# A change to a kernel

A Trainium2 kernel in raw Bass. Each change is traced through the code before it is run; then its result is given, and at the end why.

## The inputs

From the reference program:

~~~python
D_MODEL = 1024
BATCH = 1
SEQ = 256
DEPTH = 2
HEAD_DIM = 64
N_HEADS_A = 4
N_HEADS_B = 4
N_HEADS_C = 4
N_HEADS_D = 4
N_KV_D = 2
DIFF_DIM = HEAD_DIM // 2
IDX_HEADS = 8
IDX_DIM = 64
TOPK_MAX = 256
WINDOW = 128
BLOCK = 128
D_FF = 4 * D_MODEL
D_PLE = 256
ROPE_THETA = 10000.0
EPS = 1e-6
NEG_INF = -1e30
MIX_WIDTH = (N_HEADS_A + N_HEADS_B + N_HEADS_C + N_HEADS_D) * HEAD_DIM
SPLIT_WIDTHS = (
    N_HEADS_A * HEAD_DIM, N_HEADS_A * HEAD_DIM, N_HEADS_A * HEAD_DIM,
    IDX_HEADS * IDX_DIM, IDX_DIM, IDX_HEADS,
    N_HEADS_B * HEAD_DIM, N_HEADS_B * HEAD_DIM, N_HEADS_B * HEAD_DIM,
    N_HEADS_B,
    N_HEADS_C * HEAD_DIM, N_HEADS_C * HEAD_DIM, N_HEADS_C * HEAD_DIM,
    N_HEADS_D * HEAD_DIM, N_KV_D * HEAD_DIM, N_KV_D * HEAD_DIM,
)
D_IN = sum(SPLIT_WIDTHS)
D_MIX = D_MODEL
A_DIM = D_MIX // 4
A_GROUPS = 4
A_CHUNK = 128
B_HEAD_DIM = 128
B_DIM = D_MIX // 2
B_HEADS = B_DIM // B_HEAD_DIM
B_CONV = 4
B_CHUNK = 64
C_HEAD_DIM = 64
C_QBLOCK = 128
def setup_inputs(seed=0):
    out = dict(first_inputs(seed))
    for name, value in second_inputs(seed + 1).items():
        if name != "x":
            out[name + "_2"] = value
    return out
def setup_inputs(seed=0):
    import zlib
    import numpy as np
    out = dict(_drawn_inputs(seed))
    spreads = {}
    factors = {'lambda_q2': 3.304,
     'a_ln_g_2': 25.028,
     'a_ln_b_2': 28.665,
     'a_bs_2': 7.547,
     'b_norm_g_2': 14.982}
    for name, (base, spread) in spreads.items():
        noise = np.random.default_rng([zlib.crc32(name.encode()), seed]).standard_normal(out[name].shape)
        drawn = base * np.exp(spread * noise) if base else spread * noise
        out[name] = __import__('jax').numpy.asarray(drawn.astype(out[name].dtype))
    for name, factor in factors.items():
        out[name] = (out[name] * factor).astype(out[name].dtype)
    return out
~~~

## The kernel

This version passes the check below. Parts that the changes do not touch are left out, as marked.

~~~python
import math
from contextlib import ExitStack
import numpy as np
import concourse.bass as bass
from concourse import mybir
F32 = mybir.dt.float32
F32R = mybir.dt.float32r
I32 = mybir.dt.int32
U32 = mybir.dt.uint32
ALU = mybir.AluOpType
ACT = mybir.ActivationFunctionType
AX_X = mybir.AxisListType.X
P = 128
D = 1024
S = 256
NTB = S // P
KT = D // P
DEPTH = 2
# ... lines 19 to 36 left out
FT2 = FF2 // P
CH2 = 256
NCH2 = FF2 // CH2
NE = 8
N_TAPS = DEPTH * 4 * 12
ALPHA = (2.0 * DEPTH) ** 0.25
# ... lines 43 to 46 left out
HALF = FF2 // 2
# ... lines 48 to 50 left out
CT_N = 2 * NE + 2
PIECES = [(0, 512), (512, 512), (1024, HALF - 1024)]
DVE_AHEAD = 3
# ... lines 54 to 74 left out
    for tb in range(NTB):
# ... lines 76 to 104 left out
        self.sem, self.made, self.seen = sem, 0, {}
# ... lines 106 to 108 left out
def build(nc, at, n_const, const_d, w, out_d):
    ctx = ExitStack()
    def sb(name, shape, dt=F32):
        return ctx.enter_context(nc.sbuf_tensor(name, shape, dt))
    def sig(name):
        return Signal(ctx.enter_context(nc.semaphore(name)))
    def parts_at(name, base, o, shape):
        return nc.alloc_sbuf_tensor_at(name, shape, F32R, offset=base + 4 * o)
    def padded_to(n):
        at_ = (nc.sbuf_base + 31) // 32 * 32
        if at_ % n:
            sb(f"gap_at_{at_}", [P, -at_ % n // 4])
# ... lines 121 to 124 left out
    ring = sb("ring", [P, R, SLOT])
    ring_lo = parts_at("ring_lo", ring_base, 0, [P, R, SLOT])
    ring_hi = sb("ring_hi", [P, H, SLOT], F32R)
    xTh_base = padded_to(LINE)
    xT = sb("xT", [P, 2, KT, S], F32R)
    xTl_base = xTh_base + 4 * KT * S
    xTh, xTl = xT[:, 0], xT[:, 1]
    X = sb("X", [P, NTB, D])
    XN = sb("XN", [P, NTB, D])
    VEC = sb("VEC", [P, 2, D])
    ARENA_N = 17472
    arena_base = padded_to(LINE)
    ARENA = sb("ARENA", [P, ARENA_N])
    AT_ = sb("AT_", [P, 8, P])
    RW = sb("RW", [P, KT, NE])
    RWS = sb("RWS", [P, KT, 2 * NE], F32R)
    RWh, RWl = RWS[:, :, 0:NE], RWS[:, :, NE:]
    C = sb("C", [P, n_const])
    COLS = sb("COLS", [P, N_TAPS + 8])
    SM = sb("SM", [P, 900])
    POS = sb("POS", [P, NTB], I32)
    IDX = sb("IDX", [P, NTB, 8], U32)
# ... lines 147 to 153 stand in the diff
    def c(name):
        o, n = at[name]
        return C[:, o:o + n]
    ident = c("ident")
    small_at = [0]
    def small(n):
        o = small_at[0]
        small_at[0] += n
        assert small_at[0] <= 900
        return SM[:, o:o + n]
    p_bf, p_sink = small(8), small(8)
    p_lam = small(256).rearrange("p (v l d) -> p v l d", v=4, l=2)
    p_sub = small(128).rearrange("p (l d) -> p l d", l=2)
    p_alog, p_dt = small(8), small(8)
    p_bn = small(256).rearrange("p (l d) -> p l d", l=2)
    ssq, ms, rstd = small(2), small(2), small(2)
    posf = small(2)
    nmx = small(8).rearrange("p (b m) -> p b m", b=2)
    rsum = small(8).rearrange("p (b m) -> p b m", b=2)
    esk = small(8).rearrange("p (b m) -> p b m", b=2)
    rinv = small(8).rearrange("p (b m) -> p b m", b=2)
    warm = small(DEPTH)
    nsink = small(4)
    lamt = small(4)
    top8 = small(8)
    gc16, kds8, eg8, bek8 = small(16), small(8), small(8), small(8)
    EGL = small(16).rearrange("p (t h c) -> p t h c", t=2, h=4)
    iws, cums = small(16).rearrange("p (t h) -> p t h", t=2), small(8).rearrange("p (t h) -> p t h", t=2)
    ea4 = small(4)
# ... lines 183 to 188 stand in the diff
    PROJ = ar(0, NTB * D_IN).rearrange("p (t n) -> p t n", t=NTB)
    o = NTB * D_IN
    QKT = ar(o, 21 * S).rearrange("p (b s) -> p b s", b=21)
# ... lines 192 to 212 left out
    LF = sb("LF", [P, NTB, 4])
    GL = sb("GL", [P, NTB, 4])
    BETA = sb("BETA", [P, NTB, 4])
    ROT = sb("ROT", [P, 384])
# ... lines 217 to 225 left out
    JUNK = ar(o - 3584, NTB * D).rearrange("p (t n) -> p t n", t=NTB)
# ... lines 227 to 232 left out
    PLR = ar(0, NTB * D).rearrange("p (t n) -> p t n", t=NTB)
# ... lines 234 to 265 left out
    ALN = sb("ALN", [P, 2, 2, 256])
    hT2h = parts_at("hT2h", arena_base, 0, [P, FT2, S])
    hT2l = parts_at("hT2l", arena_base, FT2 * S, [P, FT2, S])
    HS = ar(2 * FT2 * S, 2 * NTB * CH2).rearrange("p (b t n) -> p b t n", b=2, t=NTB)
    HB2 = ar(2 * FT2 * S + 1024, 2 * NTB * CH2).rearrange("p (b t n) -> p b t n", b=2, t=NTB)
# ... lines 271 to 276 left out
    HST = ar(2 * FT2 * S, 1024).rearrange("p (b m s) -> p b m s", b=2, m=2)
    HBT2 = ar(2 * FT2 * S + 1024, 1024).rearrange("p (b m s) -> p b m s", b=2, m=2)
    hEh = parts_at("hEh", arena_base, 0, [P, FT2, P])
    hEl = parts_at("hEl", arena_base, FT2 * P, [P, FT2, P])
    om = 2 * FT2 * P
    PmR = parts_at("Pm", arena_base, om, [P, NTB, P])
    Pm = PmR[:, :, :].bitcast(F32)
    XG = AT_[:, :, :].rearrange("p k n -> p (k n)")
    PmT = parts_at("PmT", arena_base, om + 256, [P, NTB, P])
# ... lines 286 to 291 stand in the diff
    xgTl = parts_at("xgTl", arena_base, 2 * FT2 * S + 2 * HALF, [P, KT, P])
    e_raw = nc.alloc_sbuf_tensor_at("e_raw", [P, KT, HALF], F32, offset=ring_base)
    e_lo = parts_at("e_lo", ring_base, 0, [P, KT, HALF])
    e_hi = parts_at("e_hi", ring_base, KT * HALF, [P, KT, HALF])
    RK = ar(om + 4608, NTB * CT_N).rearrange("p (t e) -> p t e", t=NTB)
    CW = ar(om + 4608 + 64, NTB * CT_N).rearrange("p (t e) -> p t e", t=NTB)
    LG = ar(om + 4608 + 192, NTB * NE).rearrange("p (t e) -> p t e", t=NTB)
    SELECTED = ar(om + 4608 + 208, 2 * NTB * NE).rearrange("p (w t e) -> p w t e", w=2, t=NTB)
    SEL, OH = SELECTED[:, 0], SELECTED[:, 1]
    TOPV = ar(om + 4608 + 240, NTB * 8).rearrange("p (t e) -> p t e", t=NTB)
    IDXF = ar(om + 4608 + 256, NTB * 8).rearrange("p (t e) -> p t e", t=NTB)
    PR = ar(om + 4608 + 272, NTB * 4).rearrange("p (t e) -> p t e", t=NTB)
# ... lines 304 to 309 stand in the diff
    c_loaded = [sig("first_tables_loaded"), sig("tables_loaded")]
    pos_loaded = sig("positions_loaded")
# ... lines 312 to 333 left out
    dstep, astep, pstep = sig("dve_step"), sig("act_step"), sig("pool_step")
# ... lines 335 to 361 left out
    m_silu, m_hb = sig("e_silu"), sig("e_hidden")
    m_tf, m_th, m_tt = sig("e_t_full"), sig("e_t_high"), sig("e_t_taken")
# ... lines 364 to 371 stand in the diff
    r_g, r_h, r_l = sig("first_gather_half"), sig("first_tokens_high"), sig("first_tokens_low")
    n_use = {"pe": 0, "dve": 0, "act": 0}
# ... lines 374 to 376 left out
    def step(eng, ins, s):
        ins.then_inc(s.sem, 1)
        s.made += 1
        eng.wait_ge(s.sem, s.made)
# ... lines 381 to 435 left out
    def _(sp):
# ... lines 437 to 458 left out
        sp.dma_start(X[:, 0, :], w["x"][0, 0:P, :]).then_inc(x_loaded[0].sem, 16)
        for n, use in enumerate(TILES):
            if n == LEAD:
                sp.dma_start(X[:, 1, :], w["x"][0, P:S, :]).then_inc(x_loaded[1].sem, 16)
# ... lines 463 to 478 left out
        def expert(i, e):
            ds = bass.ds(e, 1)
# ... lines 481 to 497 left out
        for q, (tb, cs) in enumerate([(0, slice(0, D)), (1, slice(0, D // 2)), (1, slice(D // 2, D))]):
# ... lines 499 to 502 left out
    def maps(kind, j=0):
# ... lines 504 to 512 left out
    UNITS = [(kind, j, tb) for tb in range(NTB) for kind, j in (("c", 0), ("c", 1), ("d", 0), ("b", 0), ("a", 0))]
# ... lines 514 to 550 left out
    def _(pe):
# ... lines 552 to 612 left out
        def cols_tile(slots, j, tb, width, bank, groups=range(4), product=product, dst=G):
# ... lines 614 to 619 left out
        def rows_tile(slots, m, ah, al, k0, n, tb, out, groups=range(4), product=product):
# ... lines 621 to 630 left out
        def lead(src, ready, part, banks_of, slots_per_half, tail, after_first=None, ahead=1):
# ... lines 632 to 676 left out
        def first_cols(src, ready, widths, by, times=1, by2=None, ahead=1):
# ... lines 678 to 681 left out
        def chunk_cols(width, banks, by, dst=G):
# ... lines 683 to 755 left out
        def product_tokens(src, ready, by, tail, after_first=None):
# ... lines 757 to 763 left out
        for l in range(DEPTH):
# ... lines 765 to 855 left out
            def masks(u):
                kind, j, tb = UNITS[u]
# ... lines 858 to 867 left out
            def logits(u):
                kind, j, tb = UNITS[u]
# ... lines 870 to 893 left out
            def values(u, taken=None):
                kind, j, tb = UNITS[u]
# ... lines 896 to 1078 left out
        for l in range(DEPTH):
# ... lines 1080 to 1089 left out
            for q, i in enumerate(SEQ2):
                n0, n1 = IN2_CHUNKS[i]
                b = 2 * (q % 2)
                if 1 <= i <= 3:
                    banks_free([b, b + 1])
                    out = G[:, b:b + 2, :].rearrange("p b (m s) -> p (b m) s", m=2)
                    for j in range(2):
                        sh, sl = weights()
                        wh, wl = slot_cols_of(ring_hi, sh, 512), slot_cols_of(ring_lo, sl, 512)
                        for m in range(4):
                            ms_ = slice(m * P, (m + 1) * P)
                            for k in range(4):
                                first = j == 0 and k == 0
# ... lines 1103 to 1327 left out
        token_transposes(X, 1, x_half)
# ... lines 1329 to 1344 left out
        def gather_half(bank, half):
            g4 = G[:, bank, :].rearrange("p (k j) -> p k j", k=4)
            for k in range(4):
                cs = slice((4 * half + k) * P, (4 * half + k + 1) * P)
                for tb in range(NTB):
                    last = pe.matmul(g4[:, k, :], X[:, tb, cs], Pm[:, tb, :], start=(tb == 0), stop=(tb == 1))
# ... lines 1351 to 1355 left out
            last.then_inc(m_g.sem, 1)
        def token_of_slot(bank):
# ... lines 1358 to 1369 stand in the diff
        gather_half(4, 1).then_inc(m_g.sem, 1)
        assert n_use["pe"] == U0
        def expert_pe(i, first=False):
# ... lines 1373 to 1385 left out
            def down_e(hf, c0, c1):
                hi8, lo8 = (a[:, :, :].rearrange("p u n -> p (u n)") for a in (e_hi, e_lo))
                for c_ in range(c0, c1):
                    k, h, o_ = c_ // 2, c_ % 2, 512 * c_
                    if c_ == 0 or (o_ + 511) // HALF > (o_ - 1) // HALF:
                        pe.wait_ge(w_lo.sem, i * UNITS_E + (U0 + (4 + hf) * KT + (o_ + 511) // HALF + 1))
                    kk = hf * JT + k
                    last = product(Sp[:, h, :], hEh[:, kk, :], hEl[:, kk, :], hi8[:, o_:o_ + 512], lo8[:, o_:o_ + 512],
                                   kk == 0, kk == FT2 - 1)
                    if (o_ + 512) // HALF > o_ // HALF:
                        last.then_inc(w_used.sem, 1)
            if first:
# ... lines 1398 to 1400 left out
            for j in range(4 * KT):
                if first and j == 4:
                    pe.wait_ge(m_gd.sem, 1)
                if j == 2 * KT:
                    pe.wait_ge(m_silu.sem, i * 2 + 1)
# ... lines 1406 to 1422 stand in the diff
                    hidden_e(0)
            pe.wait_ge(m_t.sem, i + 1)
# ... lines 1425 to 1432 left out
        with pe.Fori(1, NE) as i:
# ... lines 1434 to 1436 left out
        with pe.If(over > 0):
            with pe.Fori(NE, 2 * NE) as i:
                expert_pe(i)
        n_all = pe.value_load(FLAG[0:1, 1:2], min_val=NE, max_val=2 * NE)
        pe.wait_ge(m_gd.sem, n_all + 1)
        for h in range(2):
            pe.wait_ge(z_l.sem, h + 1)
            cs = slice(h * 512, (h + 1) * 512)
            for tb in range(NTB):
                pe.matmul(G[:, 2 * tb + h, :], PmT[:, tb, :], YBh[:, cs], start=True, stop=False)
                pe.matmul(G[:, 2 * tb + h, :], PmT[:, tb, :], YBl[:, cs], start=False, stop=True).then_inc(z_s.sem, 1)
    @block.scalar
    def _(act):
# ... lines 1450 to 1452 left out
        def high_parts(upto):
            while n_hi[0] < min(upto, U0):
# ... lines 1455 to 1461 left out
                nc.scalar.activation(ring_hi[:, n % H, 0:m], ring[:, n % R, 0:m], ACT.Copy).then_inc(w_hi.sem, 1)
# ... lines 1463 to 1471 left out
        def evac(dst, scale=1.0):
            t1()
            n = dst.free_size()
            nc.scalar.activation(dst, T[1][:, 0:n].rearrange("p (k s) -> p k s", k=dst.shape[1]), ACT.Copy, scale=scale).then_inc(t_taken[1].sem, 1)
        def high_evac(i, dst, bank=None):
            n_x[i] += 1
            act.wait_ge(x_full[i].sem, n_x[i])
            nc.scalar.activation(dst, (T[i] if bank is None else bank)[:, :].rearrange("p (k s) -> p k s", k=dst.shape[1]), ACT.Copy).then_inc(x_hi[i].sem, 1)
# ... lines 1480 to 1487 left out
        def mean_square(src, tb):
            nc.scalar.activation(XN[:, tb, :], src, ACT.Square, scale=D ** -0.5, accum_out=ssq[:, tb:tb + 1]).then_inc(s_ssq.sem, 1)
# ... lines 1490 to 1494 left out
        def mean_square_of_product(tb, src=G):
# ... lines 1496 to 1511 left out
        def heads_evac(dst, bank=T[0], scale=1.0):
            act.wait_ge(p_full.sem, p_full.next("act"))
            n = dst.free_size()
            nc.scalar.activation(dst, bank[:, 0:n].rearrange("p (k s) -> p k s", k=dst.shape[1]), ACT.Copy, scale=scale).then_inc(p_taken.sem, 1)
        def exps(u):
            kind, j, tb = UNITS[u]
# ... lines 1518 to 1525 left out
        def scaled_evac(tb, halves=range(2)):
            for i in halves:
                n_x[i] += 1
                act.wait_ge(x_scaled[i].sem, n_x[i])
                nc.scalar.activation(xTh[:, 4 * i:4 * i + 4, tb * P:(tb + 1) * P], scaled_of(tb, i), ACT.Copy).then_inc(x_hi[i].sem, 1)
        def first_square(tb):
            act.wait_ge(x_loaded[tb].sem, 16)
            nc.scalar.activation(JUNK[:, tb, :], X[:, tb, :], ACT.Square, scale=D ** -0.5, accum_out=ssq[:, tb:tb + 1]).then_inc(s_ssq.sem, 1)
        for l in range(DEPTH):
# ... lines 1535 to 1642 left out
            def hidden_side(ch):
                for m in range(2):
# ... lines 1645 to 1649 left out
                    nc.scalar.activation(HBT[:, ch % 2, 2 * m:2 * m + 2, :], src, ACT.Copy).then_inc(h_side.sem, 1)
            def hidden_high(ch):
                for m in range(2):
                    act.wait_ge(h_made.sem, 2 * (N_HT * l + ch - 2) + m + 1)
                    nc.scalar.activation(hTh[:, 4 * ch + 2 * m:4 * ch + 2 * m + 2, :], HBT[:, ch % 2, 2 * m:2 * m + 2, :], ACT.Copy).then_inc(h_hi.sem, 1)
# ... lines 1655 to 1679 left out
            nc.scalar.activation(PLR[:, 0, :], Sp[:, :, :].rearrange("p b n -> p (b n)"), ACT.Copy).then_inc(a2pe.sem, 1)
            met(1, 3)
            act.wait_ge(w_used.sem, n_use["act"])
            nc.scalar.activation(PLR[:, 1, :], Sp[:, :, :].rearrange("p b n -> p (b n)"), ACT.Copy).then_inc(a2d.sem, 1)
# ... lines 1684 to 1699 left out
        for l in range(DEPTH):
# ... lines 1701 to 1728 left out
            for q, i in enumerate(SEQ2):
# ... lines 1730 to 1744 left out
                elif i <= 3:
                    nc.scalar.activation(PAD[:, 4 * (i - 1) + 2:4 * i, 3:], G[:, b + 1, :].rearrange("p (m s) -> p m s", m=2), ACT.Copy).then_inc(g_act.sem, 1)
                else:
                    o_ = BA2 + (n0 - 2560)
                    nc.scalar.activation(P2[:, 1, o_:o_ + n1 - n0], G[:, b + 1, 0:n1 - n0], ACT.Copy).then_inc(g_act.sem, 1)
# ... lines 1750 to 1784 left out
            nc.scalar.activation(WTs[:, :, :, :], Sp[:, :, :].rearrange("p c (i t) -> p c i t", i=8), ACT.Copy).then_inc(a2pe.sem, 1)
# ... lines 1786 to 1802 left out
            if l == 0:
# ... lines 1804 to 1806 left out
                def low_products(ch):
                    for m in range(2):
# ... lines 1809 to 1812 left out
                        nc.scalar.activation(HBT[:, ch % 2, 2 * m:2 * m + 2, :], ffn_banks(ch, m)[:, :, S:2 * S], ACT.Copy).then_inc(f_side.sem, 1)
                for ch in range(NCH2 + 1):
# ... lines 1815 to 1829 left out
                    if ch > 2:
                        act.wait_ge(f_made.sem, ch - 2)
                        nc.scalar.activation(hT2h[:, 2 * ch - 2:2 * ch, :], HBT2[:, (ch - 1) % 2], ACT.Copy).then_inc(f_hi.sem, 1)
                met(FT2 // 2, 1)
# ... lines 1834 to 1836 left out
        def first_tokens(half):
# ... lines 1838 to 1841 left out
            nc.scalar.activation(xgTh[:, 4 * half:4 * half + 4, :], G[:, 3 + half, :].rearrange("p (k j) -> p k j", k=4), ACT.Copy).then_inc(r_h.sem, 1)
        def gather_act(i):
            act.wait_ge(m_g.sem, i + 1)
# ... lines 1845 to 1851 stand in the diff
                act.wait_ge(e_slot[u].sem, i * (16 * UNITS_E // KT) + 16 * (j // KT + 1))
                act.wait_ge(w_used.sem, i * UNITS_E + (U0 + j - KT + 1))
                nc.scalar.activation(e_hi[:, u, :], e_raw[:, u, :], ACT.Copy).then_inc(w_hi.sem, 1)
            def gates(hf):
                act.wait_ge(w_used.sem, i * UNITS_E + (U0 + (2 * hf + 1) * KT))
                nc.scalar.activation(HSe, G[:, 0:3, :].rearrange("p b n -> p (b n)")[:, 0:HALF], ACT.Silu).then_inc(m_silu.sem, 1)
            def hidden_e(hf):
                act.wait_ge(m_tf.sem, i * 2 + (hf + 1))
                src = G[:, 3:6, :].rearrange("p b (q t) -> p (b q) t", q=4)[:, 0:JT, :]
# ... lines 1861 to 1867 stand in the diff
                    first_tokens(j - 3)
                if first and j == KT - 1:
                    act.wait_ge(d2a.sem, d2a.next("act"))
                    nc.scalar.activation(PR[:, :, 0:1], PR[:, :, 0:1], ACT.Exp).then_inc(a2d.sem, 1)
# ... lines 1872 to 1883 left out
        with act.Fori(1, NE) as i:
            expert_act(i)
        act.wait_ge(m_flag.sem, 1)
        over = act.value_load(FLAG[0:1, 0:1], min_val=0, max_val=1)
        with act.If(over > 0):
# ... lines 1889 to 1894 stand in the diff
        for tb in range(NTB):
            act.wait_ge(f_sum.sem, 2 * tb + 2)
            nc.scalar.activation(ar(2 * FT2 * S + tb * HALF, D), ACC[:, tb, :], ACT.Identity, scale=-1.0 / D, accum_out=mv[:, tb, 0:1]).then_inc(f_mean.sem, 1)
            act.wait_ge(f_mean.sem, tb + 1)
            nc.scalar.activation(ar(2 * FT2 * S + tb * HALF, D), ACC[:, tb, :], ACT.Square, bias=mv[:, tb, 0:1], accum_out=mv[:, tb, 1:2]).then_inc(f_sq.sem, 1)
    TWO_PI = 2 * math.pi
    PI_A = float(np.float32(6.28125))
    PI_B = float(np.float32(TWO_PI - PI_A))
    PI_C = float(np.float32(TWO_PI - PI_A - np.float64(np.float32(TWO_PI - PI_A))))
# ... lines 1904 to 1906 left out
    def _(dve):
# ... lines 1908 to 1910 left out
        def do(ins, s=None):
            step(dve, ins, s or dstep)
        def low_parts(upto):
            while n_lo[0] < min(upto, U0):
# ... lines 1915 to 1918 left out
                v.tensor_tensor(ring_lo[:, n % R, cs], ring[:, n % R, cs], ring_hi[:, n % H, cs].bitcast(F32), ALU.subtract).then_inc(w_lo.sem, 1)
        def low_half(half):
# ... lines 1921 to 1924 left out
            last = v.tensor_tensor(ring_lo[:, n % R, cs], ring[:, n % R, cs], ring_hi[:, n % H, cs].bitcast(F32), ALU.subtract)
# ... lines 1926 to 1934 left out
        def low_evac(i, dst, high, bank=None):
            n_x[i] += 1
            dve.wait_ge(x_hi[i].sem, n_x[i])
            v.tensor_tensor(dst, (T[i] if bank is None else bank)[:, :].rearrange("p (k s) -> p k s", k=dst.shape[1]), high.bitcast(F32), ALU.subtract).then_inc(x_taken[i].sem, 1)
# ... lines 1939 to 1969 left out
        def g_tokens(tb, src=G):
            return src[:, 2 * tb:2 * tb + 2, :].rearrange("p b n -> p (b n)")
        def normed_product(tb, gain, src=G):
# ... lines 1973 to 2002 left out
        def gained(tb):
            for i in range(2):
                dve.wait_ge(x_full[i].sem, n_x[i] + 1)
                v.tensor_tensor(scaled_of(tb, i), T[i][:, :].rearrange("p (k s) -> p k s", k=4),
                                GAIN_T[:, 4 * i:4 * i + 4].unsqueeze(2).to_broadcast([P, 4, P]), ALU.mult).then_inc(x_scaled[i].sem, 1)
            for i in range(2):
# ... lines 2009 to 2011 left out
                v.tensor_tensor(xTl[:, ks, toks], scaled_of(tb, i), xTh[:, ks, toks].bitcast(F32), ALU.subtract).then_inc(x_taken[i].sem, 1)
# ... lines 2013 to 2047 left out
        for l in range(DEPTH):
# ... lines 2049 to 2112 left out
            def maxima(u):
                kind, j, tb = UNITS[u]
# ... lines 2115 to 2120 left out
            def weigh(u):
                kind, j, tb = UNITS[u]
# ... lines 2123 to 2128 left out
            def out(u):
                kind, j, tb = UNITS[u]
# ... lines 2131 to 2201 left out
            def hidden_low(ch):
                for m in range(2):
                    dve.wait_ge(h_hi.sem, 2 * (N_HT * l + ch - 2) + m + 1)
                    ks = slice(4 * ch + 2 * m, 4 * ch + 2 * m + 2)
                    v.tensor_tensor(hTl[:, ks, :], HBT[:, ch % 2, 2 * m:2 * m + 2, :], hTh[:, ks, :].bitcast(F32), ALU.subtract).then_inc(h_lo.sem, 1)
# ... lines 2207 to 2263 left out
        def post_norm(f_of, ready, dst, s, gains_no, s_out=d2p, s_back=p2d, between=None, quarter=False):
# ... lines 2265 to 2296 left out
        for l in range(DEPTH):
# ... lines 2298 to 2423 left out
            for lv in range(1, LEVELS):
# ... lines 2425 to 2436 left out
                if 2 <= lv <= NTB + 1:
# ... lines 2438 to 2442 left out
                    do(v.tensor_tensor(KD[:, cs, :], src, kds8[:, cs].unsqueeze(2).to_broadcast([P, 4, P]), ALU.mult), t_taken[0])
                    if lv == 2:
                        rotation_ended(1)
                if 3 <= lv <= NTB + 2:
# ... lines 2447 to 2450 left out
                    do(v.tensor_tensor(z, z, p_bn[:, l, :].unsqueeze(1).to_broadcast([P, 4, P]), ALU.mult))
# ... lines 2452 to 2462 left out
            def less_state(n):
# ... lines 2464 to 2466 left out
                for hs in PAIRS if n < 3 else (slice(0, 4),):
                    cs = slice(4 * tb + hs.start, 4 * tb + hs.stop)
                    do(v.tensor_tensor(DT[rows, cs, :], VB[rows, cs, :], G[rows, 0, :].rearrange("p (h e) -> p h e", h=4)[:, hs], ALU.subtract), d2pe)
            def next_state(n):
                tb, half = n // 2, n % 2
                behind = STATE[(n + 1) % 2]
                do(v.tensor_tensor(behind, STATE[n % 2], EGL[:, tb, :, half].unsqueeze(2).to_broadcast([P, 4, P]), ALU.mult))
# ... lines 2474 to 2487 left out
            scaled_heads(0)
            less_state(3)
# ... lines 2490 to 2498 stand in the diff
            scaled_heads(1)
            met(0, 3)
# ... lines 2501 to 2503 left out
            if l == 0:
                post_norm(g_tokens, block_sum, X, d2pe, 2 * DEPTH + 2 * l + 1)
            else:
                post_norm(g_tokens, block_sum, X, d2pe, 2 * DEPTH + 2 * l + 1, r_ms, r_root, route_tables, True)
            vec_free.append(d2pe.made)
            if l == 0:
                block_evac(1)
                met(0, LEAD)
                for ch in range(NCH2 + 1):
# ... lines 2513 to 2533 left out
                    if ch > 2:
                        dve.wait_ge(f_hi.sem, ch - 2)
                        v.tensor_tensor(hT2l[:, ks, :], HBT2[:, (ch - 1) % 2], hT2h[:, ks, :].bitcast(F32), ALU.subtract).then_inc(f_lo.sem, 1)
                met(FT2 // 2, 0)
                post_norm(lambda tb: g_tokens(tb, G if tb else Sp), block_sum, X, d2pe, 2 * DEPTH + 2 * l + 2)
                vec_free.append(d2pe.made)
                met(0)
        def route(tb):
            dve.wait_ge(pe2d.sem, pe2d.next("dve"))
            do(v.tensor_reduce(LG[:, tb, :], ROUTE[:, tb, :, :].rearrange("p w e -> p e w"), AX_X, ALU.add))
# ... lines 2544 to 2548 left out
        do(v.tensor_copy(IDXF, IDX[:, :, :]))
        do(v.tensor_tensor(SELECTED, c("iota")[:, 0:NE].unsqueeze(1).unsqueeze(1).to_broadcast([P, 2, NTB, NE]),
                           IDXF[:, :, 0:2].rearrange("p t w -> p w t").unsqueeze(3).to_broadcast([P, 2, NTB, NE]), ALU.is_equal))
        do(v.tensor_tensor(ANY, SEL, OH, ALU.add), d2pe)
        do(v.tensor_scalar(LG, ANY, -1e6, 1e6, ALU.mult, ALU.add))
        do(v.tensor_tensor(PR[:, :, 0:1], TOPV[:, :, 1:2], TOPV[:, :, 0:1], ALU.subtract), d2a)
        dve.wait_ge(pe2d.sem, pe2d.next("dve"))
        do(v.tensor_tensor(RK[:, :, 0:8], LG, COUNTS.rearrange("p (t e) -> p t e", t=2), ALU.add))
        def slots(i):
            for tb in range(NTB):
                last = v.tensor_scalar(PmR[:, tb, :], c("iota"), RK[:, tb, bass.ds(i, 1)], None, ALU.is_equal)
# ... lines 2560 to 2570 stand in the diff
            do(v.tensor_reduce(CNT[:, 0:1], TOTALS, AX_X, ALU.max))
            do(v.tensor_scalar(CNT[:, 1:2], CNT[:, 0:1], float(P), None, ALU.is_gt))
            do(v.tensor_scalar(CNT[:, 2:3], CNT[:, 1:2], float(NE), float(NE), ALU.mult, ALU.add))
            do(v.tensor_copy(FLAG[:, :], CNT[:, 1:3]), m_flag)
            do(v.tensor_scalar(RK[:, :, 8:16], RK[:, :, 0:8], float(P), None, ALU.subtract))
        def token_weights():
            dve.wait_ge(a2d.sem, a2d.next("dve"))
            do(v.tensor_scalar(PR[:, :, 1:2], PR[:, :, 0:1], 1.0, None, ALU.add))
            do(v.reciprocal(PR[:, :, 2:3], PR[:, :, 1:2]))
            do(v.tensor_tensor(PR[:, :, 3:4], PR[:, :, 0:1], PR[:, :, 2:3], ALU.mult))
            for tb in range(NTB):
                do(v.tensor_scalar(CW[:, tb, 1:9], SEL[:, tb, :], PR[:, tb, 2:3], None, ALU.mult))
                do(v.scalar_tensor_tensor(CW[:, tb, 1:9], OH[:, tb, :], PR[:, tb, 3:4], CW[:, tb, 1:9], ALU.mult, ALU.add))
            do(v.tensor_copy(CW[:, :, 9:17], CW[:, :, 1:9]))
        def first_tokens(half):
            dve.wait_ge(r_h.sem, half + 1)
# ... lines 2587 to 2594 stand in the diff
        def tokens_of_slots(i):
            v.tensor_tensor(SLOTS[:, 0:2], Sp[:, 0, 0:1].to_broadcast([P, 2]), c("less"), ALU.add).then_inc(m_u.sem, 1)
            dve.wait_ge(m_u.sem, i + 1)
            v.tensor_scalar(ROWS[:, :], SLOTS[:, 0:1], 0.0, None, ALU.max).then_inc(m_t.sem, 1)
        def expert_dve(i, first=False):
            def low_part(j):
                u = j % KT
                dve.wait_ge(w_hi.sem, i * UNITS_E + (U0 + j + 1))
                v.tensor_tensor(e_lo[:, u, :], e_raw[:, u, :], e_hi[:, u, :].bitcast(F32), ALU.subtract).then_inc(w_lo.sem, 1)
            def gated_e(hf):
                dve.wait_ge(m_silu.sem, i * 2 + (hf + 1))
                dve.wait_ge(w_used.sem, i * UNITS_E + (U0 + (2 * hf + 2) * KT))
                up = G[:, 3:6, :].rearrange("p b n -> p (b n)")[:, 0:HALF]
                v.tensor_tensor(HBe.rearrange("p j q -> p q j"), HSe.rearrange("p (q j) -> p q j", j=JT), up.rearrange("p (q j) -> p q j", j=JT),
                                ALU.mult).then_inc(m_hb.sem, 1)
            def hidden_e(hf):
                dve.wait_ge(m_th.sem, i * 2 + (hf + 1))
                src = G[:, 3:6, :].rearrange("p b (q t) -> p (b q) t", q=4)[:, 0:JT, :]
# ... lines 2613 to 2621 stand in the diff
                if first and j == 2:
                    overflow()
# ... lines 2624 to 2641 stand in the diff
                if j == 2 * KT + 1 + DVE_AHEAD:
                    hidden_e(0)
                if j == 4 * KT - 1 + DVE_AHEAD:
                    gated_e(1)
                if j == 4 * KT + 2 + DVE_AHEAD:
                    hidden_e(1)
                if j == 5 * KT + 2 + DVE_AHEAD:
# ... lines 2649 to 2651 left out
        with dve.Fori(1, NE) as i:
            expert_dve(i)
        over = dve.value_load(FLAG[0:1, 0:1], min_val=0, max_val=1)
        with dve.If(over > 0):
# ... lines 2656 to 2664 stand in the diff
            v.tensor_tensor(YBl[:, cs], Sp[:, h, :], YBh[:, cs].bitcast(F32), ALU.subtract).then_inc(z_l.sem, 1)
        def added(tb, h):
            cs = slice(h * 512, (h + 1) * 512)
            dve.wait_ge(z_s.sem, 2 * h + tb + 1)
            v.scalar_tensor_tensor(ACC[:, tb, cs], G[:, 2 * tb + h, :], CW[:, tb, bass.ds(n_all, 1)], ACC[:, tb, cs],
                                   ALU.mult, ALU.add).then_inc(f_sum.sem, 1)
        def centred_out(tb):
            dve.wait_ge(f_mean.sem, tb + 1)
            do(v.scalar_tensor_tensor(XN[:, tb, :], ACC[:, tb, :], mv[:, tb, 0:1], VEC[:, 0, :], ALU.add, ALU.mult))
        def finished(tb, cs):
            v.scalar_tensor_tensor(XN[:, tb, cs], XN[:, tb, cs], rstd[:, tb:tb + 1], VEC[:, 1, cs], ALU.mult, ALU.add).then_inc(f_out.sem, 1)
        for tb in range(NTB):
# ... lines 2677 to 2682 left out
        finished(0, slice(0, D))
# ... lines 2684 to 2688 left out
    def _(pool):
        g = nc.gpsimd
        def load(dst, src, s=loaded):
# ... lines 2692 to 2694 left out
        def root(tb, src, eps, s):
            step(pool, g.tensor_scalar(ms[:, tb:tb + 1], src, eps, None, ALU.add), pstep)
# ... lines 2697 to 2712 left out
        def asked(dst, src, n, s_in=d2p, s_out=p2d):
            pool.wait_ge(s_in.sem, s_in.next("pool"))
            power(dst, src, n, s_out)
        def rope(x, cos, sin, heads, width, a, b, s=None):
# ... lines 2717 to 2719 left out
            step(pool, g.tensor_tensor(a, xv, cos.unsqueeze(1).to_broadcast([P, heads, width]), ALU.mult), pstep)
            step(pool, g.tensor_tensor(b[:, :, 0:hw], xv[:, :, hw:], sin[:, 0:hw].unsqueeze(1).to_broadcast([P, heads, hw]), ALU.mult), pstep)
            step(pool, g.tensor_tensor(b[:, :, hw:], xv[:, :, 0:hw], sin[:, hw:].unsqueeze(1).to_broadcast([P, heads, hw]), ALU.mult), pstep)
            step(pool, g.tensor_tensor(xv, a, b, ALU.add), s or pstep)
        def gains(q, name, l):
            vec_loaded[q].made += 16
# ... lines 2726 to 2731 stand in the diff
        gains(0, "norm_post_mix", 0)
        for l in range(DEPTH):
            if l:
# ... lines 2735 to 2741 left out
            def sliding(tb):
                rotated(D_Q, 4, 64, tb)
                rotated(D_K, 2, 64, tb)
                for q, col in enumerate((D_K, D_K + 64)):
                    last = g.tensor_copy(IKD[:, 1 + q, tb, :].rearrange("p (r d) -> p r d", r=2),
                                         PROJ[:, tb, col:col + 64].unsqueeze(1).to_broadcast([P, 2, 64]))
# ... lines 2748 to 2771 left out
        for l in range(DEPTH):
# ... lines 2773 to 2779 left out
            for tb in range(NTB):
                pool.wait_ge(o_ms.sem, o_ms.next("pool"))
                cs = slice(4 * tb, 4 * tb + 4)
                step(pool, g.tensor_scalar(ms8[:, cs], ms8[:, cs], 1e-6, None, ALU.add), pstep)
# ... lines 2784 to 2790 left out
            if l + 1 < DEPTH:
                load(WSA, w["a_ws_2"][l + 1].rearrange("g t s -> t g s"), misc_loaded)
            pool.wait_ge(d2pe.sem, vec_free[2 * l])
# ... lines 2794 to 2817 stand in the diff
            power(rstd[:, tb:tb + 1], ms[:, tb:tb + 1], 1, f_p)
    ctx.close()
_INS = ["x", "p", "positions", "w_in", "b_forget", "lambda_q1", "lambda_k1", "lambda_q2", "lambda_k2", "diff_subln",
# ... lines 2821 to 2824 left out
def kernel(**inputs):
# ... lines 2826 to 2830 left out
    for name in _INS:
        a = np.ascontiguousarray(inputs[name])
        arrays[f"in_{name}"] = a
        w[name] = nc.dram_tensor(f"in_{name}", a.shape, mybir.dt.from_np(a.dtype), kind="ExternalInput").ap()
    arrays["shape_tables"] = table
    const_d = nc.dram_tensor("shape_tables", table.shape, F32, kind="ExternalInput").ap()
    out_d = nc.dram_tensor("out", (1, S, D), F32, kind="ExternalOutput").ap()
# ... lines 2838 to 2840 left out
~~~

## The check

Each version is built for the chip and then run in the instruction-level simulator with its race detector on. The run must end, and the outputs must be finite and agree with the reference within bounds. A version can fail by a data race, a semaphore race, a deadlock, NaN or inf, wrong values, a read of memory that it has not written, or a refusal by the build. The simulator fills memory that was never written with NaN and refuses most reads of bytes that still belong to an earlier tile.

## Change 1, to the kernel above

~~~diff
--- before.py
+++ after.py
@@ -147,7 +147,11 @@
     FLAG = sb("FLAG", [P, 2], I32)
     TOKEN = sb("TOKEN", [P, NTB, 2], F32R)
     ROWS = sb("ROWS", [P, 1], U32)
+    YROWS = sb("YROWS", [P, 4 * NTB], U32)
     rows_d = nc.dram_tensor("rows_of_x", (S, D), F32, kind="Internal").ap()
+    Y_ZERO, Y2_ZERO = (NE - 1) * P, NE * P
+    y_d = nc.dram_tensor("rows_of_y", (Y_ZERO + 1, D), F32, kind="Internal").ap()
+    y2_d = nc.dram_tensor("rows_of_later_y", (Y2_ZERO + 1, D), F32, kind="Internal").ap()
     G = ctx.enter_context(nc.psum_tensor("G", [P, 6, 512], F32))
     T = [G[:, 4 + i, :] for i in range(2)]
     Sp = ctx.enter_context(nc.psum_tensor("Sp", [P, 2, 512], F32))
@@ -183,6 +187,7 @@
     ms8, r8 = small(8), small(8)
     bst = small(24).rearrange("p (t n) -> p t n", t=2)
     mv = small(4).rearrange("p (t n) -> p t n", t=2)
+    zeros = small(D // P)
     def ar(o, n):
         assert o + n <= ARENA_N, (o, n)
         return ARENA[:, o:o + n]
@@ -286,6 +291,7 @@
     ACC = ar(om + 512, NTB * D).rearrange("p (t n) -> p t n", t=NTB)
     HSe = ar(2 * FT2 * S, HALF)
     HBe = ar(2 * FT2 * S + HALF, HALF).rearrange("p (j q) -> p j q", j=JT)
+    YB = ar(om + 2560, D)
     YBh = parts_at("YBh", arena_base, om + 2560, [P, D])
     YBl = parts_at("YBl", arena_base, 2 * FT2 * S + 2 * HALF + 1024, [P, D])
     xgTh = parts_at("xgTh", arena_base, om + 3584, [P, KT, P])
@@ -304,6 +310,9 @@
     CNT = ar(om + 4608 + 280, 16)
     SLOTS = ar(om + 4608 + 312, 4)
     ANY = ar(om + 4608 + 296, NTB * NE).rearrange("p (t e) -> p t e", t=NTB)
+    RANKED = ar(om + 4608 + 320, 2 * NTB * NE).rearrange("p (w t e) -> p w t e", w=2, t=NTB)
+    RANK, YROW, YTMP, YFIRST = (ar(om + 4608 + 352 + 2 * NTB * i, 2 * NTB) for i in range(4))
+    YIN = [[XN[:, 0, :], XN[:, 1, :]], [ar(2 * FT2 * S + 2 * HALF + 1024 + tb * D, D) for tb in range(NTB)]]
     ROUTE = G[:, 0:NTB, 0:2 * NE].rearrange("p t (w e) -> p t w e", w=2)
     COUNTS, TOTALS = G[:, 2, 0:2 * NE], G[:, 5, 0:NE]
     x_loaded = [sig("x_loaded0"), sig("x_loaded1")]
@@ -364,8 +373,10 @@
     m_i, m_u, m_t, m_x = sig("e_token_of_slot"), sig("e_slots_known"), sig("e_token_of_slot_taken"), sig("e_token_rows")
     x_stored = sig("rows_of_x_stored")
     m_p, m_g, m_gd, m_ga = sig("e_slots"), sig("e_gathered"), sig("e_gather_taken_dve"), sig("e_gather_taken_act")
-    m_yh, m_y = sig("e_y_high_part"), sig("e_y_taken")
-    m_sc, m_acc = [sig("e_scattered0"), sig("e_scattered1")], sig("tables_cleared_then_e_added")
+    m_yh = sig("e_y_evicted")
+    y_ranked, y_stored, y_zero = sig("rows_of_y_ranked"), sig("zero_row_then_e_y_stored"), sig("later_zero_row_stored")
+    y2step = sig("pool_step_on_later_rows")
+    y_in, y2_in, y_added = sig("rows_of_y_landed"), sig("later_rows_of_y_landed"), sig("rows_of_y_added")
     f_sum, f_mean, f_sq = sig("final_sum"), sig("final_mean"), sig("final_squares")
     r_ms, r_root = sig("router_norm_moments"), sig("router_norm_roots")
     z_h, z_l, z_s = sig("last_y_high_part"), sig("last_y_low_part"), sig("last_scattered")
@@ -1358,12 +1369,6 @@
             for tb in range(NTB):
                 last = pe.matmul(Sp[:, bank, 0:2], PmR[:, tb, :], TOKEN[:, tb, :], start=(tb == 0), stop=(tb == 1))
             last.then_inc(m_i.sem, 1)
-        def scatter(tb):
-            for h in range(2):
-                cs = slice(h * 512, (h + 1) * 512)
-                pe.matmul(Sp[:, h, :], PmT[:, tb, :], YBh[:, cs], start=True, stop=False)
-                last = pe.matmul(Sp[:, h, :], PmT[:, tb, :], YBl[:, cs], start=False, stop=True)
-            last.then_inc(m_sc[tb].sem, 1)
         banks_free(range(4))
         pe.wait_ge(m_p.sem, 1)
         gather_half(3, 0).then_inc(r_g.sem, 1)
@@ -1406,17 +1411,9 @@
                 if j == 3 * KT:
                     pe.wait_ge(m_tt.sem, i * 2 + 1)
                 columns_e(j)
-                if j == 3 and not first:
-                    pe.wait_ge(m_y.sem, i)
-                    scatter(0)
-                if j == KT - 1 and not first:
-                    pe.wait_ge(m_acc.sem, 2 * i + 2)
-                    scatter(1)
-                if first and j == KT:
-                    token_of_slot(1)
                 if j == KT + 4:
                     if not first:
-                        pe.wait_ge(m_acc.sem, 2 * i + 3)
+                        pe.wait_ge(m_yh.sem, i)
                     pe.wait_ge(m_p.sem, i + 2)
                     token_of_slot(0)
                 if j == 2 * KT + 1:
@@ -1845,7 +1842,8 @@
             nc.scalar.activation(xgTh[:, :, :], G[:, 0:2, :].rearrange("p b (k j) -> p (b k) j", k=4), ACT.Copy).then_inc(m_ga.sem, 1)
         def result(n):
             act.wait_ge(w_used.sem, n * UNITS_E + U0)
-            nc.scalar.activation(YBh[:, :], Sp[:, :, :].rearrange("p b n -> p (b n)"), ACT.Copy).then_inc(m_yh.sem, 1)
+            act.wait_ge(y_stored.sem, n * 16)
+            nc.scalar.activation(YB, Sp[:, :, :].rearrange("p b n -> p (b n)"), ACT.Copy).then_inc(m_yh.sem, 1)
         def expert_act(i, first=False):
             def high_part(j):
                 u = j % KT
@@ -1861,7 +1859,6 @@
                 nc.scalar.activation(hEh[:, hf * JT:(hf + 1) * JT, :], src, ACT.Copy).then_inc(m_th.sem, 1)
             for j in range(UNITS_E):
                 if j == ACT_AHEAD and not first:
-                    act.wait_ge(m_p.sem, i + 1)
                     result(i)
                 high_part(j)
                 if first and j in (3, 4):
@@ -1889,6 +1886,7 @@
             with act.Fori(NE, 2 * NE) as i:
                 expert_act(i)
         n_all = act.value_load(FLAG[0:1, 1:2], min_val=NE, max_val=2 * NE)
+        act.wait_ge(y_stored.sem, n_all * 16)
         act.wait_ge(w_used.sem, n_all * UNITS_E + U0)
         for h in range(2):
             nc.scalar.activation(YBh[:, h * 512:(h + 1) * 512], Sp[:, h, :], ACT.Copy).then_inc(z_h.sem, 1)
@@ -2490,9 +2488,8 @@
             dilated_out(1)
             met(0, 1)
             def route_tables():
-                do(v.memset(ACC, 0.0), m_acc)
-                do(v.memset(RK, 1e6), m_acc)
-                do(v.memset(CW, 0.0), m_acc)
+                do(v.memset(RK, 1e6))
+                do(v.memset(CW, 0.0))
                 do(v.tensor_copy(TOKEN[:, :, :], c("token").rearrange("p (t n) -> p t n", t=NTB)))
             block_evac(0)
             gated(1)
@@ -2560,11 +2557,9 @@
             last.then_inc(m_p.sem, 1)
         def tokens_low():
             v.tensor_tensor(xgTl[:, :, :], G[:, 0:2, :].rearrange("p b (k j) -> p (b k) j", k=4), xgTh[:, :, :].bitcast(F32), ALU.subtract).then_inc(m_gd.sem, 1)
-        def add_back(i, tb):
-            dve.wait_ge(m_sc[tb].sem, i)
-            dve.wait_ge(m_acc.sem, i * 2 + (tb + 1))
-            v.scalar_tensor_tensor(ACC[:, tb, :], Sp[:, :, :].rearrange("p b n -> p (b n)"), CW[:, tb, bass.ds(i, 1)], ACC[:, tb, :],
-                                   ALU.mult, ALU.add).then_inc(m_acc.sem, 1)
+        def ranks():
+            do(v.tensor_tensor(RANKED, SELECTED, RK[:, :, 0:8].unsqueeze(1).to_broadcast([P, 2, NTB, NE]), ALU.mult))
+            do(v.tensor_reduce(RANK.rearrange("p (w t) -> p w t", w=2), RANKED, AX_X, ALU.add), y_ranked)
         slots(0)
         def overflow():
             dve.wait_ge(pe2d.sem, pe2d.next("dve"))
@@ -2587,8 +2582,6 @@
             hs = slice(4 * half, 4 * half + 4)
             v.tensor_tensor(xgTl[:, hs, :], G[:, 3 + half, :].rearrange("p (k j) -> p k j", k=4), xgTh[:, hs, :].bitcast(F32),
                             ALU.subtract).then_inc(m_gd.sem if half else r_l.sem, 1)
-        def result_low():
-            v.tensor_tensor(YBl[:, :], Sp[:, :, :].rearrange("p b n -> p (b n)"), YBh[:, :].bitcast(F32), ALU.subtract).then_inc(m_y.sem, 1)
         def slots_to_tokens():
             for tb in range(NTB):
                 v.tensor_scalar(PmT[:, tb, :], c("iota"), SLOTS[:, tb:tb + 1], None, ALU.is_equal)
@@ -2613,9 +2606,6 @@
                 ks = slice(hf * JT, (hf + 1) * JT)
                 v.tensor_tensor(hEl[:, ks, :], src, hEh[:, ks, :].bitcast(F32), ALU.subtract).then_inc(m_tt.sem, 1)
             for j in range(UNITS_E):
-                if j == DVE_AHEAD and not first:
-                    dve.wait_ge(m_yh.sem, i)
-                    result_low()
                 low_part(j)
                 if first and j == 0:
                     first_tokens(0)
@@ -2624,18 +2614,14 @@
                     first_tokens(1)
                 if first and j == 2 * KT - 3:
                     token_weights()
-                if j == 3 + DVE_AHEAD and not first:
-                    add_back(i, 0)
+                if first and j == 3 * KT:
+                    ranks()
                 if j == KT - 1 + DVE_AHEAD:
-                    if first:
-                        dve.wait_ge(m_i.sem, 1)
-                        do(v.tensor_tensor(SLOTS[:, 0:2], Sp[:, 1, 0:1].to_broadcast([P, 2]), c("less"), ALU.add))
-                    else:
-                        add_back(i, 1)
-                    slots_to_tokens()
+                    if not first:
+                        slots_to_tokens()
                     slots(i + 1)
                 if j == 2 * KT + DVE_AHEAD - 1:
-                    dve.wait_ge(m_i.sem, i + 2)
+                    dve.wait_ge(m_i.sem, i + 1)
                     tokens_of_slots(i)
                 if j == 2 * KT - 1 + DVE_AHEAD:
                     gated_e(0)
@@ -2656,9 +2642,7 @@
             with dve.Fori(NE, 2 * NE) as i:
                 expert_dve(i)
         n_all = dve.value_load(FLAG[0:1, 1:2], min_val=NE, max_val=2 * NE)
-        dve.wait_ge(m_acc.sem, n_all * 2 + 1)
-        for tb in range(NTB):
-            do(v.scalar_tensor_tensor(ACC[:, tb, :], X[:, tb, :], ALPHA, ACC[:, tb, :], ALU.mult, ALU.add))
+        dve.wait_ge(y_added.sem, 1)
         for h in range(2):
             cs = slice(h * 512, (h + 1) * 512)
             dve.wait_ge(z_h.sem, h + 1)
@@ -2726,6 +2710,7 @@
             pool.dma_start(VEC[:, q, :], w[name][l].partition_broadcast(P)).then_inc(vec_loaded[q].sem, 16)
         def gains_loaded(q):
             pool.wait_ge(vec_loaded[q].sem, vec_loaded[q].made)
+        step(pool, g.memset(zeros, 0.0), pstep)
         pool.wait_ge(c_loaded[0].sem, 16)
         rms()
         pool.wait_ge(w_used.sem, LEAD)
@@ -2794,24 +2779,80 @@
             if l == DEPTH - 1:
                 for tb in range(NTB):
                     pool.dma_start(rows_d[tb * P:(tb + 1) * P, :], X[:, tb, :]).then_inc(x_stored.sem, 16)
+                for dst, s in ((y_d[Y_ZERO:, :], y_stored), (y2_d[Y2_ZERO:, :], y_zero)):
+                    pool.dma_start(dst.rearrange("o (p n) -> (o p) n", p=P), zeros).then_inc(s.sem, 16)
             gains(0, "ln2_g_2", l)
             gains(1, "ln2_b_2", l)
             for q in range(2):
                 gains_loaded(q)
             if l == 0:
                 layer_norm()
+        def rows_stored(i):
+            pool.wait_ge(m_yh.sem, i + 1)
+            dst, b = (y_d, i) if i < NE - 1 else (y2_d, i - (NE - 1))
+            pool.dma_start(dst[b * P:(b + 1) * P, :], YB).then_inc(y_stored.sem, 16)
+        def tokens_times_alpha():
+            for tb in range(NTB):
+                step(pool, g.tensor_scalar(ACC[:, tb, :], X[:, tb, :], ALPHA, None, ALU.mult), pstep)
+        def numbers_of_rows():
+            pool.wait_ge(y_ranked.sem, 1)
+            step(pool, g.tensor_scalar(YROW.rearrange("p (w t) -> p w t", w=2), IDXF[:, :, 0:2].rearrange("p t w -> p w t"), float(P), None, ALU.mult), pstep)
+            step(pool, g.tensor_tensor(YROW, YROW, RANK, ALU.add), pstep)
+            step(pool, g.tensor_scalar(YFIRST, RANK, float(P), None, ALU.is_lt), pstep)
+            step(pool, g.tensor_scalar(YTMP, YROW, float(Y_ZERO), float(Y_ZERO), ALU.min, ALU.subtract), pstep)
+            step(pool, g.tensor_tensor(YTMP, YTMP, YFIRST, ALU.mult), pstep)
+            step(pool, g.tensor_scalar(YTMP, YTMP, float(Y_ZERO), None, ALU.add), pstep)
+            step(pool, g.tensor_copy(YROWS[:, 0:2 * NTB], YTMP), pstep)
+        def numbers_of_later_rows():
+            step(pool, g.tensor_scalar(YTMP, YROW, float(Y_ZERO), None, ALU.is_ge), y2step)
+            step(pool, g.tensor_tensor(YTMP, YTMP, YFIRST, ALU.mult), y2step)
+            step(pool, g.tensor_scalar(RANK, YROW, float(Y_ZERO + Y2_ZERO), None, ALU.subtract), y2step)
+            step(pool, g.tensor_tensor(YTMP, YTMP, RANK, ALU.mult), y2step)
+            step(pool, g.tensor_scalar(YFIRST, YFIRST, -1.0, 1.0, ALU.mult, ALU.add), y2step)
+            step(pool, g.tensor_scalar(RANK, YROW, float(Y2_ZERO), float(Y2_ZERO), ALU.min, ALU.subtract), y2step)
+            step(pool, g.tensor_tensor(RANK, RANK, YFIRST, ALU.mult), y2step)
+            step(pool, g.tensor_tensor(YTMP, YTMP, RANK, ALU.add), y2step)
+            step(pool, g.tensor_scalar(YTMP, YTMP, float(Y2_ZERO), None, ALU.add), y2step)
+            step(pool, g.tensor_copy(YROWS[:, 2 * NTB:], YTMP), y2step)
+        def rows_added(src, q0, s, stepped):
+            for w_ in range(2):
+                for tb in range(NTB):
+                    q = q0 + w_ * NTB + tb
+                    g.indirect_dma_start(YIN[w_][tb], None, src, bass.IndirectOffsetOnAxis(YROWS[:, q:q + 1], 0)).then_inc(s.sem, 16)
+            pool.wait_ge(s.sem, 16 * 2 * NTB)
+            for w_ in range(2):
+                for tb in range(NTB):
+                    weight = PR[:, tb, 2 + w_:3 + w_].to_broadcast([P, D])
+                    step(pool, g.tensor_tensor(YIN[w_][tb], YIN[w_][tb], weight, ALU.mult), stepped)
+                    last = g.tensor_tensor(ACC[:, tb, :], ACC[:, tb, :], YIN[w_][tb], ALU.add)
+                    if w_ * NTB + tb < 2 * NTB - 1 or q0:
+                        step(pool, last, stepped)
+            if not q0:
+                last.then_inc(y_added.sem, 1)
         def expert_pool(i):
             pool.wait_ge(m_t.sem, i + 1)
             pool.wait_ge(m_g.sem, i + 1)
             g.indirect_dma_start(XG, None, rows_d, bass.IndirectOffsetOnAxis(ROWS[:, 0:1], 0)).then_inc(m_x.sem, 16)
         pool.wait_ge(x_stored.sem, 16 * NTB)
         for i in range(NE):
+            if i:
+                rows_stored(i - 1)
             expert_pool(i)
+            if i == 1:
+                tokens_times_alpha()
+                numbers_of_rows()
         pool.wait_ge(m_flag.sem, 1)
         over = pool.value_load(FLAG[0:1, 0:1], min_val=0, max_val=1)
         with pool.If(over > 0):
             for i in range(NE, 2 * NE):
+                rows_stored(i - 1)
                 expert_pool(i)
+            numbers_of_later_rows()
+            pool.wait_ge(y_zero.sem, 16)
+            pool.wait_ge(y_stored.sem, 16 * 2 * NE)
+            rows_added(y2_d, 2 * NTB, y2_in, y2step)
+        pool.wait_ge(y_stored.sem, 16 * NE)
+        rows_added(y_d, 0, y_in, pstep)
         for tb in range(NTB):
             pool.wait_ge(f_sq.sem, tb + 1)
             step(pool, g.tensor_scalar(ms[:, tb:tb + 1], mv[:, tb, 1:2], 1.0 / D, 1e-5, ALU.mult, ALU.add), pstep)
~~~

### Trace

1. The hunks in order.
 - Buffers: new `YROWS`, DRAM `y_d` of 897 rows and `y2_d` of 1025 rows.
 - `zeros` takes 8 columns of `SM`.
 - `YB` is an F32 name on `YBh`'s bytes.
 - `RANKED`, `RANK`, `YROW`, `YTMP`, `YFIRST` go into the arena; `YIN` covers `XN` and an arena range.
 - Signals: `m_y`, `m_sc`, `m_acc` go; `y_ranked`, `y_stored`, `y_zero`, `y2step`, `y_in`, `y2_in`, `y_added` arrive.
 - PE: `scatter` and `token_of_slot(1)` go; `token_of_slot(0)` waits on `m_yh`.
 - ACT: `result` writes `YB` after `y_stored`, and the final `YBh` write waits too.
 - DVE: memset of `ACC`, `add_back` and `result_low` go; `ranks` is added; the `m_i` threshold drops by one.
 - Pool: zero rows, stores per expert, row numbers, gathers and weighted sums.

2. Space. `SM` adds up as 16 + 256 + 128 + 16 + 256 = 672 through `p_bn`; the small statistics bring 680, the four softmax groups 712, `warm` to `top8` 730, `gc16` to `bek8` 770, `EGL` 786, `iws` and `cums` 810, `ea4` 814, `ms8`/`r8` 830, `bst` 854, `mv` 858. With `zeros` it is 866, under 900. `YROWS` costs 32 bytes per partition; the full SBUF total cannot be formed.

3. Arena tables. Offsets from `om + 4608`: `PR` 272–280, `CNT` 280–296, `ANY` 296–312, `SLOTS` 312–316, `RANKED` 320–352, then four groups of 4 ending at 368. No printed table overlaps. `xgTh` ends exactly at `om + 4608`.

4. Does `YIN[1]` land on live bytes? It starts at `2 * FT2 * S + 2 * HALF + 1024`, which is `YBl`'s start; its second half lies after `YBl`. `xgTl` ends at that start because it is KT*P = 1024 long. The bound is covered by the assert in `ar`; FF2 is left out, so the figure is not formed. `YBl` is now written only in the tail, where DVE first executes `dve.wait_ge(y_added.sem, 1)`. That increment sits on the last addition, and every earlier use is closed by `step`. So the gather bytes are consumed before `YBl` reuses them.

5. `YIN[0]` is `XN`. Earlier uses in the layers come before the experts; Pool reaches the gather only after its `m_t`, `m_yh` and `y_stored` waits. The later writer, `centred_out`, follows `f_mean`, which follows `f_sum`, which follows `y_added`. Closed both ways.

6. `y_stored` counted by hand. The zero row adds 16. ACT in expert 1 runs `result(1)`, waits for 16, writes `YB`, `m_yh` = 1. Pool at i = 1 waits for `m_yh` 1 and stores block 0, giving 32. `result(2)` waits for 32. Expert 4: `result(4)` waits for 64, the zero row plus blocks 0–2. Expert 7: `result(7)` waits for 112, then block 6 brings 128. The final ACT wait with `n_all` = 8 is 128. With overflow, `rows_stored(7)` to `rows_stored(14)` add 8 more, giving 256 = `16 * 2 * NE`. The Trainium skill's page on DMA warns that two DMAs in flight on one semaphore can mix their partial increments; here each store is issued only after `m_yh`, which ACT raises only after the previous full count. At most one is in flight, and the zero row is awaited before the first store.

7. Can Pool hang on `m_yh`? `rows_stored(i - 1)` needs `result(i)`, early in expert i, which needs the PE to end expert i-1. `expert_pool(i)` waits for `m_t` at i+1, raised in the middle of expert i, and gathers for the following expert. The store therefore precedes nothing that it depends on. At i = 1 Pool waits for `y_ranked`, raised once in expert 0 at j = 24. Without overflow `m_yh` ends at 7, and the last store asked for is `rows_stored(6)`, needing 7. No cycle.

8. PE into `Sp`. `token_of_slot(0)` in expert i waits for `m_yh` at i, the ACT copy of both `Sp` banks. Expert 0 skips it. DVE reads `Sp` through `tokens_of_slots`, and `pe.wait_ge(m_t.sem, i + 1)` precedes the tail of the expert that contains the down products. No bank is shared by two engines unordered.

9. `m_i` after removing `token_of_slot(1)`: expert 0 gives 1, expert i gives i+1; the wait is `i + 1`. It matches. But the removed DVE wait on `m_i` 1 in expert 0 also stood before `slots(1)`, which overwrites `PmR`. Is the PE still reading `PmR`? The remaining readers are `gather_half(3, 0)` and `gather_half(4, 1)`. DVE has by then run both `first_tokens`, at j = 0 and j = 4, waiting `r_h` 1 and 2, raised by ACT copies of the gathered banks 3 and 4. `slots(1)` is at j = 10. The ACT wait lines in its `first_tokens` are left out; the copies must follow those gathers. From expert 1 on, the wait on `m_i` in the preceding expert covers the only reader.

10. `PmT` is now read only in the tail. Expert 6 at j = 18 puts expert 7's slots into `SLOTS`; expert 7 at j = 10 turns them into `PmT`. That is the expert whose result stays in `Sp`. With overflow the same holds for 15. Weight column `n_all` is 8 or 16, matching `CW` 1:9 and 9:17. PE reads it after `z_l`, raised by DVE later in its queue. First-trip `SLOTS` is never read unwritten, because `slots_to_tokens` is skipped when `first`.

11. Row numbers, main table. With e and rank r, `RANKED` masks 1e6 by 0, so `RANK` = r and `YROW` = 128e + r. For e = 2, r = 5: 261 - 896 + 896 = 261. For e = 7: clamped to 896, the zero row. For r ≥ 128: `YFIRST` 0 gives 896. Blocks 0–6 fill rows 0–895, so every gathered row is written.

12. Later table. For e = 2, r = 130: `YROW` 386; expert 10 is stored at block 10 - 7 = 3, and its slot 2 is row 386. For e = 7, r = 5: (901 - 1920) + 1024 = 5, and expert 7 is block 0. For e = 7, r = 130: 1026 clamps to 1024, zero; expert 15 goes through the tail. For e = 2, r = 5: 1024. Blocks 0–7 cover 0–1023, and `y_zero` is awaited. No double count or hole.

13. Weights. Position 0 is `SEL` with `PR` column 2, position 1 is `OH` with column 3, as in `token_weights`. These are written at j = 13, before `y_ranked`. `IDXF` is older still. Pool inputs are all SBUF, the operands are fp32 elementwise, and the cast to U32 is on a copy. `ranks` has three free dimensions and reduces the innermost into a [P, 2, 2] view.

14. `ACC` was zeroed by DVE; now `tokens_times_alpha` writes it whole before any addition. `X` is final by `pool.wait_ge(d2pe.sem, vec_free[2 * l])` with index 2. DVE no longer adds `ALPHA` times `X`, so the residual counts once.

15. Counters under the branch. Steps inside `pool.If` use `y2step`, so `pstep` keeps its count on either path. The `y2step` total matters nowhere outside. The four gathers share a semaphore, but the wait is for all 64. The next gather set overwrites `YIN` only after stepped additions, because `q0` is 4 on the first pass.

16. The zero rows: one row of 1024 viewed as [128, 8], source `zeros` [128, 8], memset and stepped earlier. Shapes agree.

17. Weighing: no fault is found. The riskiest new access is the overwriting of `YB` while a store may still read it; `act.wait_ge(y_stored.sem, n * 16)` closes it, and the final `n_all * 16` wait does so in the tail. Uncertain remains any left-out use of the last arena range or of a removed signal. The forecast is that the version passes.

Verdict before the run: it passes the check (chance of passing: 82 in 100).

### Result

The version passed the check. It also gave the right result on a Trainium2 chip.

## Why change 1 passed

A near version deadlocked:

~~~text
DeadlockException: Deadlock detected!
simulate(): machine quiescent with 40 timeline(s) still parked — deadlock:
  core 0 I-10817: parked on SemWait { wait: SyncWait { sync_type: semaphore, id: 227, ant_name: Some("last_y_low_part"), wait_mode: sem_ge_imm, wait_value: Some(1), wait_reg: None }, receive_overhead_ns: 29 }
  core 0 I-1121: parked on SemWait { wait: SyncWait { sync_type: semaphore, id: 189, ant_name: Some("result_ready"), wait_mode: sem_ge_imm, wait_value: Some(1), wait_reg: None }, receive_overhead_ns: 0 }
[cut]
~~~

From that version to this one:

~~~diff
--- before.py
+++ after.py
@@ -376,4 +376,5 @@
     m_yh = sig("e_y_evicted")
     y_ranked, y_stored, y_zero = sig("rows_of_y_ranked"), sig("zero_row_then_e_y_stored"), sig("later_zero_row_stored")
+    y2step = sig("pool_step_on_later_rows")
     y_in, y2_in, y_added = sig("rows_of_y_landed"), sig("later_rows_of_y_landed"), sig("rows_of_y_added")
     f_sum, f_mean, f_sq = sig("final_sum"), sig("final_mean"), sig("final_squares")
@@ -2804,15 +2805,15 @@
             step(pool, g.tensor_copy(YROWS[:, 0:2 * NTB], YTMP), pstep)
         def numbers_of_later_rows():
-            step(pool, g.tensor_scalar(YTMP, YROW, float(Y_ZERO), None, ALU.is_ge), pstep)
-            step(pool, g.tensor_tensor(YTMP, YTMP, YFIRST, ALU.mult), pstep)
-            step(pool, g.tensor_scalar(RANK, YROW, float(Y_ZERO + Y2_ZERO), None, ALU.subtract), pstep)
-            step(pool, g.tensor_tensor(YTMP, YTMP, RANK, ALU.mult), pstep)
-            step(pool, g.tensor_scalar(YFIRST, YFIRST, -1.0, 1.0, ALU.mult, ALU.add), pstep)
-            step(pool, g.tensor_scalar(RANK, YROW, float(Y2_ZERO), float(Y2_ZERO), ALU.min, ALU.subtract), pstep)
-            step(pool, g.tensor_tensor(RANK, RANK, YFIRST, ALU.mult), pstep)
-            step(pool, g.tensor_tensor(YTMP, YTMP, RANK, ALU.add), pstep)
-            step(pool, g.tensor_scalar(YTMP, YTMP, float(Y2_ZERO), None, ALU.add), pstep)
-            step(pool, g.tensor_copy(YROWS[:, 2 * NTB:], YTMP), pstep)
-        def rows_added(src, q0, s):
+            step(pool, g.tensor_scalar(YTMP, YROW, float(Y_ZERO), None, ALU.is_ge), y2step)
+            step(pool, g.tensor_tensor(YTMP, YTMP, YFIRST, ALU.mult), y2step)
+            step(pool, g.tensor_scalar(RANK, YROW, float(Y_ZERO + Y2_ZERO), None, ALU.subtract), y2step)
+            step(pool, g.tensor_tensor(YTMP, YTMP, RANK, ALU.mult), y2step)
+            step(pool, g.tensor_scalar(YFIRST, YFIRST, -1.0, 1.0, ALU.mult, ALU.add), y2step)
+            step(pool, g.tensor_scalar(RANK, YROW, float(Y2_ZERO), float(Y2_ZERO), ALU.min, ALU.subtract), y2step)
+            step(pool, g.tensor_tensor(RANK, RANK, YFIRST, ALU.mult), y2step)
+            step(pool, g.tensor_tensor(YTMP, YTMP, RANK, ALU.add), y2step)
+            step(pool, g.tensor_scalar(YTMP, YTMP, float(Y2_ZERO), None, ALU.add), y2step)
+            step(pool, g.tensor_copy(YROWS[:, 2 * NTB:], YTMP), y2step)
+        def rows_added(src, q0, s, stepped):
             for w_ in range(2):
                 for tb in range(NTB):
@@ -2823,8 +2824,8 @@
                 for tb in range(NTB):
                     weight = PR[:, tb, 2 + w_:3 + w_].to_broadcast([P, D])
-                    step(pool, g.tensor_tensor(YIN[w_][tb], YIN[w_][tb], weight, ALU.mult), pstep)
+                    step(pool, g.tensor_tensor(YIN[w_][tb], YIN[w_][tb], weight, ALU.mult), stepped)
                     last = g.tensor_tensor(ACC[:, tb, :], ACC[:, tb, :], YIN[w_][tb], ALU.add)
                     if w_ * NTB + tb < 2 * NTB - 1 or q0:
-                        step(pool, last, pstep)
+                        step(pool, last, stepped)
             if not q0:
                 last.then_inc(y_added.sem, 1)
@@ -2850,7 +2851,7 @@
             pool.wait_ge(y_zero.sem, 16)
             pool.wait_ge(y_stored.sem, 16 * 2 * NE)
-            rows_added(y2_d, 2 * NTB, y2_in)
+            rows_added(y2_d, 2 * NTB, y2_in, y2step)
         pool.wait_ge(y_stored.sem, 16 * NE)
-        rows_added(y_d, 0, y_in)
+        rows_added(y_d, 0, y_in, pstep)
         for tb in range(NTB):
             pool.wait_ge(f_sq.sem, tb + 1)
~~~

The easiest break is the branch `with pool.If(over > 0):`. The helper `step` raises a Python count while the program is built (`s.made += 1`) and emits `eng.wait_ge(s.sem, s.made)`. A skipped branch still raises that count, but makes no increments at run time.

The near version put 18 such steps on `pstep` inside the branch: 10 in `numbers_of_later_rows` and 8 in `rows_added` with `q0` = 4. With the branch skipped, the first multiply of `rows_added(y_d, 0, y_in)` then waits for a value 18 above what can arrive. Pool likely parks there, so `y_added` is never raised. DVE stops at `dve.wait_ge(y_added.sem, 1)` and never raises `z_l`. The message shows a wait on `last_y_low_part` for 1, which is the PE's `pe.wait_ge(z_l.sem, h + 1)`; Pool's own entry is not in the printed part.

Here every step in the branch takes `y2step`, and no wait outside it uses that signal. `rows_added(y_d, 0, y_in, pstep)` therefore asks for the same count on either path. The rule comes from the code of `step`; the deadlock bears it out.

The trace in hindsight. The forecast was right. Step 15 decided it: `pstep` "keeps its count on either path", the fault that hung the near version. Step 17 ranked the `YB` overwrite as riskier.

Step 9 is false in "both `first_tokens`, at j = 0 and j = 4": `first_tokens(1)` follows `overflow()` under `if first and j == 2:`, so j is 2. Its conclusion stands, since `slots(1)` comes at j = 10.

Step 8 rested on left-out calls of `down_e`, step 9 on left-out ACT waits, and step 4 did not form the arena bound.

The pass settles the doubts about the arena's end and the removed signals for the run. The near version's hang implies a skipped branch, so step 12's arithmetic is likely not run.

To carry over. When a change puts instructions inside a run-time branch, check every semaphore whose wait value is counted at build time: increments made only in the branch must not be included in a wait reached after it is skipped.
